# A change to a kernel

A Trainium2 kernel in raw Bass. Each change is traced through the code before it is run; then its result is given, and at the end why.

## The inputs

From the reference program:

~~~python
D_MODEL = 1024
BATCH = 1
SEQ = 256
DEPTH = 2
D_MIX = D_MODEL
SSD_INNER = D_MIX // 2
SSD_HEAD_DIM = 64
SSD_HEADS = SSD_INNER // SSD_HEAD_DIM
SSD_GROUPS = 2
SSD_STATE = 128
SSD_CONV = 4
SSD_CHUNK = 128
SSD_XBC = SSD_INNER + 2 * SSD_GROUPS * SSD_STATE
POOL_WIDTH = D_MIX // 4
POOL_GROUPS = 4
POOL_GROUP_DIM = POOL_WIDTH // POOL_GROUPS
ATTN_WIDTH = D_MIX - SSD_INNER - POOL_WIDTH
ATTN_HEAD_DIM = 64
ATTN_HEADS = ATTN_WIDTH // ATTN_HEAD_DIM
ROPE_DIM = ATTN_HEAD_DIM // 4
ROPE_THETA = 500000.0
MOBA_BLOCK = 256
MOBA_TOPK = 3
MOBA_QCHUNK = 64
D_FF = 2816
RMS_EPS = 1e-6
OFF_Z = 0
OFF_XBC = OFF_Z + SSD_INNER
OFF_DT = OFF_XBC + SSD_XBC
OFF_POOL = OFF_DT + SSD_HEADS
OFF_Q = OFF_POOL + POOL_WIDTH
OFF_K = OFF_Q + ATTN_WIDTH
OFF_V = OFF_K + ATTN_WIDTH
IN_COLS = OFF_V + ATTN_WIDTH
GRID_W = 64
CTX_LEN = 256
HEAD_DIM = 64
N_HEADS_A = 8
N_KV_A = 2
N_HEADS_B = 8
N_KV_B = 2
G_A = N_HEADS_A // N_KV_A
G_B = N_HEADS_B // N_KV_B
QA = N_HEADS_A * HEAD_DIM
def setup_inputs(seed=0):
    out = dict(first_inputs(seed))
    for name, value in second_inputs(seed + 1).items():
        if name != "x":
            out[name + "_2"] = value
    return out
def setup_inputs(seed=0):
    import zlib
    import numpy as np
    out = dict(_drawn_inputs(seed))
    spreads = {}
    factors = {'conv_b': 4.274,
     'ctx_2': 6.201,
     'ada_b_2': 4.182,
     'norm1_g_2': 3.318,
     'norm2_g_2': 3.616,
     'qnorm_a_2': 8.0,
     'knorm_a_2': 8.0,
     'qnorm_b_2': 8.0,
     'knorm_b_2': 8.0,
     'sink_b_2': 8.0}
    for name, (base, spread) in spreads.items():
        noise = np.random.default_rng([zlib.crc32(name.encode()), seed]).standard_normal(out[name].shape)
        drawn = base * np.exp(spread * noise) if base else spread * noise
        out[name] = jnp.asarray(drawn.astype(out[name].dtype))
    for name, factor in factors.items():
        out[name] = (out[name] * factor).astype(out[name].dtype)
    return out
~~~

## The kernel

This version passes the check below. Parts that the changes do not touch are left out, as marked.

~~~python
from contextlib import ExitStack, contextmanager
import numpy as np
import concourse.bass as bass
from concourse import mybir
F32 = mybir.dt.float32
F32R = mybir.dt.float32r
ACT = mybir.ActivationFunctionType
ALU = mybir.AluOpType
AX = mybir.AxisListType.X
P = 128
S = 256
NT = S // P
D = 1024
KD = D // P
DEPTH = 2
# ... lines 16 to 18 left out
FC = 256
FB = FC // P
N1 = F1 // FC
NX = FE // FC
NM = NE * NX
GC = 512
PIECE = 2048
EPS = 1e-6
NEG = -1e30
SSD_IN, HEADS, HP = 512, 8, 64
# ... lines 29 to 32 left out
NWIDE = NE - len(CAPS)
SLOTS = sum(CAPS)
OFFS = tuple(sum(CAPS[:i]) for i in range(len(CAPS)))
LAST = NE - 1
PLAIN = OFFS[-1]
RAWS = 4
ADA = 6 * D
AC = ADA // (2 * 8)
PER_TURN = {'act_ff1': {'a_done': 2,
# ... lines 42 to 56 left out
 'act_ffn': {'a_done': 2,
             'a_free': 2,
             'd_free': 2,
             'gu0': 2,
             'raw0': 32,
# ... lines 62 to 91 stand in the diff
             'ada_in1': 16,
             'ada_sum': 2,
# ... lines 94 to 98 left out
 'dve_ff2': {'ada_bias0': 16,
# ... lines 100 to 104 left out
             'hi': 6,
             'ht_hi': 2,
# ... lines 107 to 222 stand in the diff
        self.count = {}
# ... lines 224 to 227 left out
        for turn, label in self.loops:
# ... lines 229 to 233 left out
    def loop(self, engine, label, turns, start=0):
        before = dict(self.count)
        with engine.Fori(start, start + turns) as i:
            self.loops.append((i - start if start else i, label))
            yield i
            self.loops.pop()
        per = {k: v - before.get(k, 0) for k, v in self.count.items() if v != before.get(k, 0)}
        PER_TURN_SEEN[label] = per
        for k, v in per.items():
            self.count[k] = before.get(k, 0) + v * turns
# ... lines 244 to 265 left out
def build(nc, T, out, mods):
    ctx = ExitStack()
    with ctx:
# ... lines 269 to 276 left out
        sem = Sems()
# ... lines 278 to 280 left out
        x_hi, x_lo = sb("x_hi", [P, KD, S], F32R), sb("x_lo", [P, KD, S], F32R)
        ht_hi, ht_lo = sb("ht_hi", [P, FB, S], F32R), sb("ht_lo", [P, FB, S], F32R)
        res = sb("res", [P, NT, D])
        xn = sb("xn", [P, NT, D])
        gbc = sb("gbc", [P, D])
        gcol = sb("gcol", [P, 4, KD])
        sg = sb("sg", [P, NT, FC])
        hb = sb("hb", [P, NT, FC])
        st = sb("st", [P, 2, NT])
        ident = sb("ident", [P, P])
        epsc = sb("epsc", [P, 2])
        small = sb("small", [P, 256])
# ... lines 293 to 296 left out
        mod = sb("mod", [P, KD, S])
        cmask = sb("cmask", [P, 2 * P])
        qmask = sb("qmask", [P, 3 * P])
        rcnt = sb("rcnt", [P, 2, S])
# ... lines 301 to 318 left out
        psum = ctx.enter_context(nc.psum_tensor("psum", [P, 8, 512], F32))
        Y = psum[:, 0:4, :].rearrange("p (t h) n -> p t (h n)", t=NT)
        TB, MB = psum[:, 6, :], psum[:, 7, :]
        def f(ap):
            return ap.bitcast(F32)
# ... lines 324 to 339 left out
        arg = [area(1024, 4, 384), mod[:].rearrange("p k s -> p (k s)")[:, 0:1536].rearrange("p (h n) -> p h n", n=384)]
        cT = mod
        xdt = area(3104, NT, SSD_IN)
# ... lines 343 to 345 left out
        qkT = area(6688, 4, S)
        prob = [area(7712, 384), area(5152, 384)]
        pT = [area(8096, 384), area(5536, 384)]
# ... lines 349 to 355 left out
        dtc = small[:, 52:68].rearrange("p (t h) -> p t h", h=8)
        nacs = small[:, 68:84].rearrange("p (t h) -> p t h", h=8)
        qstat = small[:, 84:108].rearrange("p (c h t) -> p c h t", c=3, t=NT)
        rope = sb("rope", [P, NT, 16])
# ... lines 360 to 390 left out
        before, count_to = rpart(0, P), rpart(P, P)
# ... lines 392 to 425 left out
        def colsof(row):
            return row.rearrange("(k p) -> p k", p=P)
# ... lines 428 to 431 left out
        def _(sp):
# ... lines 433 to 438 left out
            def plain(w, c0, n):
                v = kview(w)
                for j in range(2):
                    dst = raw[:, j, 0:4 * n].rearrange("p (k n) -> p k n", n=n)
                    piece(j, v[:, 4 * j:4 * j + 4, bass.ds(c0, n)], dst)
            def gate_up(wg, wu, c0):
                for j, w in enumerate((wg, wu)):
                    piece(j, kview(w)[:, :, bass.ds(c0, FC)],
                          raw[:, j, :].rearrange("p (k n) -> p k n", n=FC))
# ... lines 448 to 456 stand in the diff
                        down(wd, i * FC)
                else:
                    sp.wait_ge(sem["res_ready"], seen("res_ready", ada[2] * NT))
                    sp.sem_inc(sem["sp_past_wait"], 1)
                    with seen.loop(sp, label, 4) as i:
                        for q in range(2):
                            sp.wait_ge(sem[f"ada_acc{q}"], seen(f"ada_acc{q}"))
                            sp.sem_inc(sem["sp_past_wait"], 1)
                            sp.dma_start(adaw[:, q], kview(ada[0])[:, :, bass.ds(i * 2 * AC + (ada[1] * 8 + q) * AC, AC)]
                                         ).then_inc(sem[f"ada_in{q}"], 16)
                            gate_up(wg, wu, i * 2 * FC + (2 + q) * FC)
                            down(wd, i * 2 * FC + q * FC)
# ... lines 469 to 483 stand in the diff
                    for j in range(2):
                        if c == 0:
                            sp.wait_ge(sem[f"split{j}"], seen(f"split{j}"))
                        else:
                            sp.wait_ge(sem[f"ctx_used{j}"], seen(f"ctx_used{j}"))
                        sp.sem_inc(sem["sp_past_wait"], 1)
# ... lines 490 to 492 left out
                for j in range(2):
# ... lines 494 to 507 stand in the diff
                plain(T["attn_w_out_2"][0], c * GC, GC)
            ffn("sp_ffn", T["ffn_w_gate_2"][0], T["ffn_w_up_2"][0], T["ffn_w_down_2"][0],
# ... lines 510 to 520 left out
            for n, (what, c) in enumerate(PIECES):
# ... lines 522 to 526 left out
                to, arrived = raws[n % RAWS], sem[f"m_raw{n % RAWS}"]
# ... lines 528 to 538 left out
        def _(pool):
# ... lines 540 to 544 left out
            def load(dst, src, name="consts"):
                pool.dma_start(dst, src, allow_slow_non_contiguous=True).then_inc(sem[name], 16)
            nc.gpsimd.memset(uw[0][:], 0.0).then_inc(sem["pool_zero"], 1)
            nc.gpsimd.memset(uw[1][:], 0.0).then_inc(sem["pool_zero"], 1)
            nc.gpsimd.memset(poolw[:], 0.0).then_inc(sem["pool_zero"], 1)
            nc.gpsimd.memset(gcol[:], 0.0).then_inc(sem["pool_zero"], 1)
            nc.gpsimd.memset(epsc[:, 0:1], EPS).then_inc(sem["pool_zero"], 1)
# ... lines 552 to 564 stand in the diff
                    for q in range(2):
                        pool.wait_ge(sem["ada_row"], seen("ada_bias_free"))
# ... lines 567 to 570 left out
                        pool.wait_ge(sem["ada_row"], seen("ada_row"))
# ... lines 572 to 576 left out
            def link(ins):
                ins.then_inc(sem["pool_step"], 1)
                pool.wait_ge(sem["pool_step"], seen("pool_step"))
            def gains_in():
                pool.wait_ge(sem["x_lo"], seen("x_lo", KD))
                pool.sem_inc(sem["pool_past_wait"], 1)
            def columns(cols):
                gains_in()
                for n, (i, src) in enumerate(cols):
                    pool.dma_start(gcol[:, i, 0:src.shape[1]], src, allow_slow_non_contiguous=True).then_inc(sem["gain"], 16)
            def row(src):
                pool.wait_ge(sem["res_ready"], seen("res_ready", NT))
                pool.sem_inc(sem["pool_past_wait"], 1)
                pool.dma_start(gbc[:], bc(src)).then_inc(sem["gain_row"], 16)
            def pool_branch(l):
                W = T["pool_w"][l]
                pool.wait_ge(sem["uq_out"], seen("uq_out"))
# ... lines 594 to 596 left out
                src, dst = a, b
                link(nc.gpsimd.tensor_copy(um[:], a[:, :, PAD:n]))
                for g in range(4):
# ... lines 600 to 606 left out
                    src, dst = dst, src
                nc.gpsimd.tensor_tensor(um[:], pm[:], um[:], ALU.subtract).then_inc(sem["pooled"], 1)
            def mixer_loads(l):
                for dst, src in [(convw, T["conv_w"][l].rearrange("j (c p) -> p j c", p=P)),
                                 (convb, T["conv_b"][l].rearrange("(c p) -> p c", p=P)),
                                 (dskip, bc(T["d_skip"][l])), (dtb, T["dt_bias"][l].unsqueeze(1)),
                                 (alog, T["a_log"][l].unsqueeze(1))] + [
# ... lines 614 to 621 stand in the diff
                columns([(0, colsof(T["mix_norm_pre"][l]))])
                row(T["mix_norm_post"][l])
                for c in range(2):
                    pool.dma_start(crow[c], T["ada_b_2"][0][bass.ds(l * D + c * GC, GC)].unsqueeze(0)).then_inc(sem["ctx_bias"], 16)
                pool_branch(l)
                for c in range(2):
                    pool.wait_ge(sem["ctx_row"], seen("ctx_row"))
                    pool.sem_inc(sem["pool_past_wait"], 1)
                    pool.dma_start(M[0, 0, bass.ds(l * D + c * GC, GC)].unsqueeze(0), crow[c]).then_inc(sem["ctx_stored"], 16)
# ... lines 631 to 633 left out
                nc.gpsimd.memset(gcol[:, 0, 6:8], 1.0).then_inc(sem["gain_one"], 1)
# ... lines 635 to 637 left out
                pool.wait_ge(sem["ctx_stored"], seen("ctx_stored", 32))
# ... lines 639 to 665 left out
        def _(pe):
            seen = Seen()
            seen.count.update({"split0": 1, "split1": 1, "split2": 1, "x_lo": 8, "ada_acc0": 1, "ada_acc1": 1})
            pe.sem_inc(sem["a_done"], 2)
# ... lines 670 to 675 left out
            def keep_busy(bank, n):
                for _ in range(n):
                    pe.matmul(bank[:, 0:P], ident[:], ident[:], start=True, stop=True)
            def split_in():
                for j in range(2):
                    pe.wait_ge(sem[f"split{j}"], seen(f"split{j}"))
            def wview(n):
                b = par[0]
                return [w[:, b, :, 0:4 * n].rearrange("p j (k n) -> p j k n", n=n) for w in (a_hi, a_lo)]
            fresh = [False]
            def x_in(k):
                if fresh[0]:
                    pe.wait_ge(sem["x_lo"], seen("x_lo"))
                    fresh[0] = k < KD - 1
            def plain_tok(outs, n, c0=0, w=None, last=True, rows=False):
                w = w or n
                wh, wl = wview(n)
                for t in range(NT):
# ... lines 694 to 699 left out
                        ins.then_inc(sem["y0"], 1)
                if last:
                    ins.then_inc(sem["a_done"], 1)
# ... lines 703 to 714 left out
                    ins.then_inc(sem["a_done"], 1)
# ... lines 716 to 718 left out
            def gate_up():
                split_in()
                b = par[0]
                for t in range(NT):
                    for k in range(KD):
                        x_in(k)
                        wh, wl = (w[:, b, :, k * FC:(k + 1) * FC] for w in (a_hi, a_lo))
                        ins = mm3(psum[:, 4 + t, :].rearrange("p (a n) -> p a n", n=FC),
                                  x_hi[:, k, t * P:(t + 1) * P], x_lo[:, k, t * P:(t + 1) * P],
                                  wh, wl, k == 0, k == KD - 1)
                    ins.then_inc(sem["a_done"] if t else sem["gu0"], 1)
                par[0] ^= 1
# ... lines 731 to 733 left out
                    pe.wait_ge(sem["d_half"], seen("d_half"))
                else:
                    pe.wait_ge(sem["split2"], seen("split2"))
                pe.wait_ge(sem["ht"], seen("ht"))
# ... lines 738 to 741 left out
                        pe.wait_ge(sem["split2"], seen("split2"))
# ... lines 743 to 746 left out
                        ins.then_inc(sem["y0"], 1)
# ... lines 748 to 753 left out
                ins.then_inc(sem["t_psum"], 1)
            def column_sum(q):
                pe.wait_ge(sem[f"ada_acc{q}"], seen(f"ada_acc{q}"))
                pe.matmul(MB[0:1, 0:AC], ones[:], adaa[:, q, :], start=True, stop=True).then_inc(sem["ada_sum"], 1)
            def ffn(label, n, ada=False):
                gate_up(); turn_hidden()
                gate_up(); down(True, False)
                if ada:
                    column_sum(0)
                turn_hidden()
                with seen.loop(pe, label, (n - 3) // 2 - ada):
                    for q in range(2):
                        gate_up(); down(False, False)
                        if ada:
                            column_sum(1 - q)
                        turn_hidden()
                if ada:
                    gate_up(); down(False, False); column_sum(1); turn_hidden()
                    gate_up(); down(False, False); turn_hidden()
                for _ in range(1 + (n - 3) % 2):
                    gate_up(); down(False, False); turn_hidden()
                down(False, True)
# ... lines 776 to 854 left out
            def moe_spread(r):
                rows = summed(r)
                pe.wait_ge(sem["m_yc"], r - NWIDE + 1)
                for t in range(NT):
                    to = spread[0:rows, r - NWIDE, t * P:(t + 1) * P]
# ... lines 860 to 864 left out
            def moe_turn(c):
                wide, r, j = ORDER[c]
                to = psum[:, banks_of(c)[0], :]
# ... lines 868 to 878 left out
            def moe():
                moe_route()
                for c in range(NM):
# ... lines 882 to 884 left out
                    if c in SPREAD:
                        moe_spread(SPREAD[c])
                    moe_turn(c)
                moe_down(NM - 1)
            def to_x(busy=0, after=5):
                keep_busy(TB, busy)
                for t in range(NT):
                    pe.wait_ge(sem["xn_ready"], seen("xn_ready"))
                    for k in range(KD):
                        if t and k == KD // 2:
                            pe.wait_ge(sem["xn_ready"], seen("xn_ready"))
                        ins = pe.transpose(psum[:, k // 2, (k % 2) * S + t * P:(k % 2) * S + (t + 1) * P],
                                           xn[:, t, k * P:(k + 1) * P], ident[:])
                        if t and k % 2:
                            ins.then_inc(sem["xt_psum"], 1)
                keep_busy(TB, after)
                fresh[0] = True
            def event(name):
                pe.wait_ge(sem[name], seen(name))
            def mixer():
                split_in(); plain_tr([MB[0:8, 0:S]], 8)
                split_in(); plain_tr(halves((4, 5)), GC)
# ... lines 907 to 917 left out
                ins.then_inc(sem["dt_psum"], 1)
# ... lines 919 to 937 left out
                    ins.then_inc(sem["acs_psum"], 1)
# ... lines 939 to 945 left out
                    ins.then_inc(sem["ssd_psum"], 1)
# ... lines 947 to 952 left out
                ins.then_inc(sem["cb_psum"], 1)
# ... lines 954 to 957 left out
                ins.then_inc(sem["xs_psum"], 1)
# ... lines 959 to 969 left out
                ins.then_inc(sem["qk_psum"], 1)
                ssd(1)
                event("pooled")
                pe.wait_ge(sem["mix_par"], seen("mix_par", 16 * 9))
# ... lines 974 to 977 left out
                ins.then_inc(sem["pool_psum"], 1)
# ... lines 979 to 984 left out
                    ins.then_inc(sem["scores"], 1)
                event("pool_out")
                for h in range(5):
# ... lines 988 to 991 left out
                        ins.then_inc(sem["pT_psum"], 1)
                    if h:
# ... lines 994 to 996 left out
                        pe.matmul(MB[:, 256 + o:320 + o], p[:, P:2 * P], v[:, 0], start=True, stop=False)
                        ins = pe.matmul(MB[:, 256 + o:320 + o], p[:, 2 * P:3 * P], v[:, 1], start=False, stop=True)
                        ins.then_inc(sem["pv_psum"], 1)
                event("ctx_row")
                to_x(5)
# ... lines 1002 to 1013 stand in the diff
                    event("heads_out")
                split_in(); plain_tok([psum[:, b + t, :] for t in range(NT)], GC)
# ... lines 1016 to 1033 left out
            def scores(p):
# ... lines 1035 to 1057 left out
            for p in range(PAIRS):
# ... lines 1059 to 1064 left out
                for v in range(2):
# ... lines 1066 to 1068 left out
                    for j in range(4):
                        ins = pe.transpose(psum[:, 4 + v, j * P:(j + 1) * P], prob2[p % 2][:, v, j * P:(j + 1) * P], ident[:])
                    ins.then_inc(sem["pT2_psum"], 1)
            pe.wait_ge(sem["pT2"], 2 * PAIRS)
            values(PAIRS - 2); values(PAIRS - 1)
            fresh[0] = True
            for c in range(2):
                split_in(); plain_tok([psum[:, 2 * t + c, :] for t in range(NT)], GC, rows=c == 1)
            to_x(20); ffn("pe_ffn", N1)
            to_x(30)
            for c, b in enumerate((4, 2, 0, 6, 4, 2)):
                if c >= 4:
                    event("conv_free")
                split_in(); plain_tr(halves((b, b + 1)), GC)
            fresh[0] = True
            for c in range(2):
                split_in(); plain_tok([psum[:, 2 * t + c, :] for t in range(NT)], GC, rows=c == 1)
            to_x(14)
            split_in(); plain_tok([MB[:, t * NE:(t + 1) * NE] for t in range(NT)], NE)
            moe()
        @block.scalar
        def _(act):
# ... lines 1091 to 1093 left out
            def go(*a, **k):
                return nc.scalar.activation(*a, **k)
            def link(ins):
                ins.then_inc(sem["act_step"], 1)
                act.wait_ge(sem["act_step"], seen("act_step"))
            def event(name):
                act.wait_ge(sem[name], seen(name))
            def unit():
                act.wait_ge(sem["a_done"], seen("a_done"))
# ... lines 1103 to 1106 left out
                    act.wait_ge(sem["a_done"], seen("a_free"))
                act.wait_ge(sem[f"raw{j}"], seen(f"raw{j}", 16))
                go(a_hi[:, par[0], j, 0:n], raw[:, j, 0:n], ACT.Copy).then_inc(sem["hi"], 1)
                par[0] ^= j
            def split_a(n=PIECE):
                split_piece(0, n)
                split_piece(1, n)
            def split_d():
                act.wait_ge(sem["d_done"], seen("d_free"))
                act.wait_ge(sem["raw2"], seen("raw2", 16))
                go(d_hi[:], raw[:, 2, :], ACT.Copy).then_inc(sem["hi"], 1)
            def hidden_hi():
                event("t_psum")
                go(ht_hi[:].rearrange("p b s -> p (b s)"), TB, ACT.Copy).then_inc(sem["ht_hi"], 1)
            def period(u, ahead):
                if u:
                    hidden_hi()
                if ahead:
                    split_a(ahead)
                event("gu0")
                go(sg[:, 0, :], psum[:, 4, 0:FC], ACT.Silu).then_inc(sem["sg0"], 1)
                if u:
# ... lines 1129 to 1142 stand in the diff
                hidden_hi()
                go(d_hi[:, D:2 * D], raw[:, 2, D:2 * D], ACT.Copy).then_inc(sem["hi"], 1)
                table(ACT.Sqrt)
            def table(func):
                c = 1 + (ACT.Sqrt, ACT.Silu, ACT.Exp).index(func)
                go(warm[:, c:c + 1], warm[:, 0:1], func)
# ... lines 1149 to 1163 stand in the diff
                else:
                    unit()
            def ffn_done(n):
                def wait(t):
                    if t == 0:
                        event("y0")
# ... lines 1170 to 1182 stand in the diff
                    for c in range(c0, c0 + 4):
# ... lines 1184 to 1186 left out
                act.wait_ge(sem["mix_par"], seen("mix_par", 16 * 9))
# ... lines 1188 to 1191 left out
                go(dts[:, 3 * S:3 * S + 1], alog, ACT.Exp).then_inc(sem["soft"], 1)
                split_a(4 * GC)
                unit()
                go(xT[:, 4:8, CPAD:CPAD + S], psum[:, 4:6, :].rearrange("p b (h s) -> p (b h) s", s=S), ACT.Copy).then_inc(sem["bc_out"], 1)
                split_a(4 * GC)
                unit()
                go(xT[:, 0:4, CPAD:CPAD + S], psum[:, 0:2, :].rearrange("p b (h s) -> p (b h) s", s=S), ACT.Copy).then_inc(sem["xs_out"], 1)
# ... lines 1199 to 1201 left out
                go(uw[0][:, :, PAD:PAD + S], psum[:, 2, :].rearrange("p (c s) -> p c s", s=S), ACT.Copy).then_inc(sem["uq_out"], 1)
# ... lines 1203 to 1207 left out
                go(qk[:, :, 256:512], kv[:, :, 0:256], ACT.Copy).then_inc(sem["kv_out"], 1)
                conv_out("xs", 0)
                unit()
                go(zs, psum[:, 0:2, :], ACT.Silu).then_inc(sem["z_out"], 1)
                for g in range(2):
                    event("arg")
                    go(arg[g], arg[g], ACT.Exp).then_inc(sem["decay"], 1)
                event("qk_psum")
                go(qkT, psum[:, 2:4, :].rearrange("p b (h s) -> p (b h) s", s=S), ACT.Copy).then_inc(sem["qkT"], 1)
                event("pool_psum")
                go(xn[:, :, 512:768], MB.rearrange("p (t n) -> p t n", t=NT), ACT.Copy).then_inc(sem["pool_out"], 1)
# ... lines 1219 to 1229 left out
                    ins.then_inc(sem["probs"], 1)
                def pT_out(h):
                    event("pT_psum")
                    go(pT[h % 2], psum[:, h, 0:384], ACT.Copy).then_inc(sem["pT"], 1)
# ... lines 1234 to 1237 left out
                pT_out(2); pT_out(3)
# ... lines 1239 to 1268 stand in the diff
            for t in range(NT):
# ... lines 1270 to 1309 left out
            def exps(p):
                act.wait_ge(sem["amax2"], p + 1)
                h = heads_of(p)
                for v in range(2):
                    n = 2 * p + v
                    go(prob2[p % 2][:, v, :], psum[:, 2 * (p % 2) + v, :], ACT.Exp, scale=rms[:, h][:, v:v + 1], bias=sm2[:, 1, n:n + 1],
                       accum_out=sm2[:, 2, n:n + 1]).then_inc(sem["probs2"], 1)
# ... lines 1317 to 1350 left out
            unit()
# ... lines 1352 to 1358 stand in the diff
                    split_a()
# ... lines 1360 to 1377 left out
            def hi(n):
                what, c = PIECES[n]
                act.wait_ge(sem[f"m_raw{n % RAWS}"], 16 * (n // RAWS + 1))
                if what < 2:
                    if c > 1:
                        act.wait_ge(sem["m_half"], HALVES[c - 1])
                    to = a_hi[:, c % 2, what, :]
                else:
# ... lines 1386 to 1389 left out
                    to = down_hi[c % 2][:]
                go(to, raws[n % RAWS], ACT.Copy).then_inc(sem["m_hi"], 1)
            def gathered(k):
                act.wait_ge(sem["m_xg"], k + 1)
                bank = k % 4
                go(xg_hi[:, k, :], psum[:, bank, 0:PLAIN], ACT.Identity, bias=gcol[:, 1, k:k + 1],
                   scale=gcol[:, 3, k:k + 1])
# ... lines 1397 to 1456 left out
        def _(dve):
# ... lines 1458 to 1470 left out
            def link(ins):
                ins.then_inc(sem["dve_step"], 1)
                dve.wait_ge(sem["dve_step"], seen("dve_step"))
            def event(name, n=1):
                dve.wait_ge(sem[name], seen(name, n))
# ... lines 1476 to 1484 left out
            def split_a(n=PIECE):
                split_piece(0, n)
                split_piece(1, n)
# ... lines 1488 to 1501 left out
            def period(u, ahead, scale=None, ada=None):
# ... lines 1503 to 1509 left out
                if ada is not None:
# ... lines 1511 to 1519 left out
                    ins.then_inc(sem[f"ada_acc{ada}"], 1)
                hidden(1, scale)
                if ada is not None:
# ... lines 1523 to 1537 stand in the diff
                event("hi")
                V.tensor_tensor(d_lo[:, D:2 * D], raw[:, 2, D:2 * D], f(d_hi[:, D:2 * D]), ALU.subtract).then_inc(sem["split2"], 1)
                unit_skip(n)
            def pre_norm(src=lambda t: res[:, t, :]):
                for t in range(NT):
                    event("root")
                    link(V.reciprocal(st[:, 1, t:t + 1], st[:, 1, t:t + 1]))
                    for c in (slice(0, D),) if t == 0 else (slice(0, D // 2), slice(D // 2, D)):
                        V.tensor_scalar(xn[:, t, c], src(t)[:, c], st[:, 1, t:t + 1], None, ALU.mult).then_inc(sem["xn_ready"], 1)
            def to_x(n_gain=1, extra=None):
                event("gain", 16 * n_gain)
                if extra:
                    event(extra)
                V.scalar_tensor_tensor(gcol[:, 3, :], gcol[:, 2, :], 1.0, gcol[:, 0, :], ALU.add, ALU.mult).then_inc(sem["scale"], 1)
# ... lines 1552 to 1561 stand in the diff
                    event("y0")
                else:
                    unit()
            def ffn_done(n):
                def wait(t):
                    if t == 0:
                        event("y0")
                    else:
                        dve.wait_ge(sem["d_done"], seen("y_done", n))
                return wait
            def post_norm(wait, normed=True):
                event("gain_row", 16)
# ... lines 1574 to 1586 stand in the diff
                a, b = dts[:, 0:S], dts[:, S:2 * S]
# ... lines 1588 to 1595 left out
                def taps(name, c0):
                    for j in range(4):
                        for c in range(c0, c0 + 4):
                            src = xT[:, c, j:j + S]
# ... lines 1600 to 1668 left out
                scale = 64.0 ** -0.5
# ... lines 1670 to 1697 left out
                V.tensor_copy(mark(), epsc[:, 0:1]).then_inc(sem["xn_ready"], 3)
                to_x(2, "gain_one")
                split_a()
# ... lines 1701 to 1720 stand in the diff
                return V.tensor_tensor(x, x, rms[:, c:c + n].unsqueeze(2).broadcast_to([P, n, 64]), ALU.mult)
# ... lines 1722 to 1733 left out
            def turned_q(y):
                event("q_gained")
# ... lines 1736 to 1742 stand in the diff
            V.tensor_scalar(nsink, nsink, -1.0, None, ALU.mult)
            V.tensor_copy(band_r[:], band[:])
            V.tensor_copy(ident_r, ident[:]).then_inc(sem["band_r"], 1)
# ... lines 1746 to 1794 left out
            def normed(p):
# ... lines 1796 to 1827 left out
            unit_skip()
# ... lines 1829 to 1835 stand in the diff
            V.memset(zT[:, :, S + 1:S + 2], 0.0)
# ... lines 1837 to 2034 left out
def kernel(**inputs):
# ... lines 2036 to 2044 left out
    T = {}
    for name, a in arrays.items():
        T[name] = nc.dram_tensor(f"in_{name}", a.shape, F32, kind="ExternalInput").ap()
# ... lines 2048 to 2052 left out
~~~

## The check

Each version is built for the chip and then run in the instruction-level simulator with its race detector on. The run must end, and the outputs must be finite and agree with the reference within bounds. A version can fail by a data race, a semaphore race, a deadlock, NaN or inf, wrong values, a read of memory that it has not written, or a refusal by the build. The simulator fills memory that was never written with NaN and refuses most reads of bytes that still belong to an earlier tile.

## Change 1, to the kernel above

~~~diff
--- before.py
+++ after.py
@@ -62,30 +62,6 @@
              'raw1': 32,
              'raw2': 32,
              't_psum': 2},
- 'act_layer': {'a_done': 30,
-               'a_free': 30,
-               'act_step': 16,
-               'amax': 4,
-               'arg': 2,
-               'ctx_stored': 32,
-               'd_free': 22,
-               'gated': 1,
-               'gu0': 22,
-               'mix_par': 144,
-               'pT_psum': 4,
-               'pool_psum': 1,
-               'qk_psum': 1,
-               'raw0': 512,
-               'raw1': 512,
-               'raw2': 352,
-               'res_ready': 6,
-               'scale': 4,
-               't_psum': 22,
-               'taps_bc': 1,
-               'taps_xs': 1,
-               'xt_psum': 16,
-               'y0': 3,
-               'y_done': 22},
  'dve_ff1': {'ada_bias0': 16,
              'ada_bias1': 16,
              'ada_in0': 16,
@@ -107,116 +83,14 @@
              'sg0': 2,
              'sg1': 2},
  'dve_ffn': {'hi': 6, 'ht_hi': 2, 'sg0': 2, 'sg1': 2},
- 'dve_layer': {'a_done': 30,
-               'acs_psum': 2,
-               'ada_bias0': 128,
-               'ada_bias1': 128,
-               'ada_in0': 128,
-               'ada_in1': 128,
-               'ada_sum': 16,
-               'bc_out': 1,
-               'cb_psum': 1,
-               'ctx_bias': 32,
-               'ctx_used1': 2,
-               'decay': 2,
-               'dt_psum': 1,
-               'dve_step': 186,
-               'gain': 80,
-               'gain_one': 1,
-               'gain_row': 48,
-               'hi': 84,
-               'ht_hi': 22,
-               'kv_out': 1,
-               'mix_par': 144,
-               'pT_psum': 4,
-               'pool_out': 1,
-               'probs': 4,
-               'pv_psum': 4,
-               'root': 14,
-               'scores': 4,
-               'sg0': 22,
-               'sg1': 22,
-               'silu_c': 1,
-               'soft': 1,
-               'ssd_psum': 2,
-               'x_hi': 32,
-               'xs_out': 1,
-               'xs_psum': 1,
-               'y0': 3,
-               'y_done': 22},
- 'pe_ff1': {'ada_acc0': 1,
-            'ada_acc1': 1,
-            'h0': 2,
-            'h1': 2,
-            'ht': 2,
-            'split0': 2,
-            'split1': 2,
-            'split2': 2},
- 'pe_ff2': {'ada_acc0': 1,
-            'ada_acc1': 1,
-            'h0': 2,
-            'h1': 2,
-            'ht': 2,
-            'split0': 2,
-            'split1': 2,
-            'split2': 2},
+ 'pe_ff1': {'ada_acc0': 1, 'ada_acc1': 1, 'h0': 2, 'h1': 2, 'ht': 2, 'split0': 2, 'split1': 2, 'split2': 2},
+ 'pe_ff2': {'ada_acc0': 1, 'ada_acc1': 1, 'h0': 2, 'h1': 2, 'ht': 2, 'split0': 2, 'split1': 2, 'split2': 2},
  'pe_ffn': {'h0': 2, 'h1': 2, 'ht': 2, 'split0': 2, 'split1': 2, 'split2': 2},
- 'pe_layer': {'acs_rows': 1,
-              'ada_acc0': 8,
-              'ada_acc1': 8,
-              'arg': 2,
-              'bc_out': 1,
-              'conv_bc': 1,
-              'conv_xs': 1,
-              'ctx_row': 2,
-              'd_half': 2,
-              'dtc': 1,
-              'h0': 22,
-              'h1': 22,
-              'ht': 22,
-              'kv_out': 1,
-              'mix_par': 144,
-              'pT': 4,
-              'pool_out': 1,
-              'pooled': 1,
-              'probs': 4,
-              'qkT': 1,
-              'raw0': 512,
-              'raw1': 512,
-              'roped': 1,
-              'seg': 2,
-              'split0': 30,
-              'split1': 30,
-              'split2': 22,
-              'uq_out': 1,
-              'x_lo': 32,
-              'xdt': 1,
-              'xn_ready': 12,
-              'xs_out': 1,
-              'z_out': 1},
  'pool_ada1': {'ada_bias_free': 2, 'ada_row': 2, 'ada_stored0': 16, 'ada_stored1': 16},
  'pool_ada2': {'ada_bias_free': 2, 'ada_row': 2, 'ada_stored0': 16, 'ada_stored1': 16},
- 'pool_layer': {'ada_bias_free': 16,
-                'ada_row': 16,
-                'ada_stored0': 128,
-                'ada_stored1': 128,
-                'ctx_row': 2,
-                'ctx_stored': 32,
-                'pool_step': 9,
-                'res_ready': 6,
-                'uq_out': 1,
-                'x_lo': 32},
  'sp_ff1': {'ada_acc0': 1, 'ada_acc1': 1, 'split0': 2, 'split1': 2, 'split2': 2},
  'sp_ff2': {'ada_acc0': 1, 'ada_acc1': 1, 'split0': 2, 'split1': 2, 'split2': 2},
- 'sp_ffn': {'split0': 1, 'split1': 1, 'split2': 1},
- 'sp_layer': {'ada_acc0': 8,
-              'ada_acc1': 8,
-              'ctx_used0': 2,
-              'ctx_used1': 2,
-              'res_ready': 6,
-              'split0': 30,
-              'split1': 30,
-              'split2': 22}}
+ 'sp_ffn': {'split0': 1, 'split1': 1, 'split2': 1}}
 PER_TURN_SEEN = {}
 class Seen:
     def __init__(self):
@@ -448,9 +322,10 @@
             def down(wd, c0):
                 piece(2, wd[bass.ds(c0, FC), :].rearrange("(b p) n -> p b n", p=P),
                       raw[:, 2, :].rearrange("p (b n) -> p b n", n=D))
-            def ffn(label, wg, wu, wd, after=(), ada=None):
-                gate_up(wg, wu, 0)
-                gate_up(wg, wu, FC)
+            def ffn(label, wg, wu, wd, after, ada=None, loaded=False):
+                if not loaded:
+                    gate_up(wg, wu, 0)
+                    gate_up(wg, wu, FC)
                 if ada is None:
                     with seen.loop(sp, label, N1 - 2) as i:
                         gate_up(wg, wu, i * FC + 2 * FC)
@@ -469,15 +344,14 @@
                     gate_up(wg, wu, (N1 - 1) * FC)
                     down(wd, (N1 - 3) * FC)
                 for n in (N1 - 2, N1 - 1):
-                    if after:
-                        after[n - N1 + 2]()
+                    after[n - N1 + 2]()
                     down(wd, n * FC)
             def layer(l):
                 W = {k: T[k][l] for k in ("ff1_w_gate", "ff1_w_up", "ff1_w_down", "w_in", "w_out",
                                           "ff2_w_gate", "ff2_w_up", "ff2_w_down")}
                 ffn("sp_ff1", W["ff1_w_gate"], W["ff1_w_up"], W["ff1_w_down"],
                     [lambda: plain(W["w_in"], *IN_UNITS[0]), lambda: plain(W["w_in"], *IN_UNITS[1])],
-                    ada=(T["ada_w_2"][l], 0, 1))
+                    ada=(T["ada_w_2"][l], 0, 1), loaded=l > 0)
                 for u in IN_UNITS[2:]:
                     plain(W["w_in"], *u)
                 for c in range(2):
@@ -494,14 +368,17 @@
                     piece(j, kview(W["w_out"])[:, 4 * j:4 * j + 4, 0:GC],
                           raw[:, j, :].rearrange("p (k n) -> p k n", n=GC), f"ctx_used{j}")
                 plain(W["w_out"], GC, GC)
-                ffn("sp_ff2", W["ff2_w_gate"], W["ff2_w_up"], W["ff2_w_down"],
-                    ada=(T["ada_w_2"][l], 1, 2))
+                if l + 1 < DEPTH:
+                    first = [lambda: gate_up(T["ff1_w_gate"][l + 1], T["ff1_w_up"][l + 1], 0),
+                             lambda: gate_up(T["ff1_w_gate"][l + 1], T["ff1_w_up"][l + 1], FC)]
+                else:
+                    first = [lambda: plain(T["attn_w_in_2"][0], 0, GC), lambda: plain(T["attn_w_in_2"][0], GC, GC)]
+                ffn("sp_ff2", W["ff2_w_gate"], W["ff2_w_up"], W["ff2_w_down"], first, ada=(T["ada_w_2"][l], 1, 2))
             sp.dma_start(res[:], T["x"][0].rearrange("(t p) n -> p t n", p=P)).then_inc(sem["x_in"], 16)
-            with seen.loop(sp, "sp_layer", DEPTH) as l:
+            for l in range(DEPTH):
                 layer(l)
             wi = T["attn_w_in_2"][0]
-            for c in range(3):
-                plain(wi, c * GC, GC)
+            plain(wi, 2 * GC, GC)
             plain(wi, 512, 256)
             plain(wi, 1280, 256)
             for c in range(2):
@@ -552,13 +429,14 @@
             nc.gpsimd.memset(epsc[:, 1:2], 4 * EPS).then_inc(sem["pool_zero"], 1)
             nc.gpsimd.memset(ones[:], 1.0).then_inc(sem["pool_zero"], 1)
             nc.gpsimd.memset(warm[:], 1.0).then_inc(sem["pool_zero"], 1)
-            CONSTS = [(ident[:], T["c_ident"]), (cmask[:, 0:S], T["c_cmask"]), (qmask[:], T["c_qmask"]),
-                      (rope[:], T["c_rope"]), (rcnt[:], T["c_rcnt"]),
-                      (small[:, 128:136], colsof(T["c_ctx_2"])), (small[:, 136:144], colsof(T["c_2"][0]))]
+            CONSTS = [(small[:, 128:136], colsof(T["c_ctx_2"])), (small[:, 136:144], colsof(T["c_2"][0])),
+                      (cmask[:, 0:S], T["c_cmask"]), (qmask[:], T["c_qmask"]), (rope[:], T["c_rope"]), (rcnt[:], T["c_rcnt"])]
+            load(ident[:], T["c_ident"], "ident_in")
+            pool.wait_ge(sem["pool_zero"], 8)
+            pool.dma_start(gcol[:, 0, 0:KD], colsof(T["ff1_norm_pre"][0]), allow_slow_non_contiguous=True).then_inc(sem["gain"], 16)
             for dst, src in CONSTS:
                 load(dst, src)
             pool.wait_ge(sem["consts"], 16 * len(CONSTS))
-            pool.wait_ge(sem["pool_zero"], 8)
             pool.sem_inc(sem["consts_in"], 1)
             def modulation(l, label, half):
                 with seen.loop(pool, label, 4) as i:
@@ -614,8 +492,11 @@
                                  (poolw[64 * (g % 2):64 * (g % 2) + 64, g // 2, 64 * (g % 2):64 * (g % 2) + 64],
                                   T["pool_w"][l, g]) for g in range(4)]:
                     pool.dma_start(dst, src, allow_slow_non_contiguous=True).then_inc(sem["mix_par"], 16)
-            with seen.loop(pool, "pool_layer", DEPTH) as l:
-                columns([(0, colsof(T["ff1_norm_pre"][l]))])
+            for l in range(DEPTH):
+                if l == 0:
+                    gains_in()
+                else:
+                    columns([(0, colsof(T["ff1_norm_pre"][l]))])
                 row(T["ff1_norm_post"][l])
                 mixer_loads(l)
                 modulation(l, "pool_ada1", 0)
@@ -1002,12 +883,12 @@
                 for c in range(2):
                     split_in()
                     plain_tok([psum[:, 2 * t + c, :] for t in range(NT)], GC, rows=c == 1)
-            event("consts_in")
+            pe.wait_ge(sem["ident_in"], 16)
             pe.wait_ge(sem["pool_zero"], 8)
-            with seen.loop(pe, "pe_layer", DEPTH):
+            for l in range(DEPTH):
                 to_x(); ffn("pe_ff1", N1, True)
-                to_x(30); mixer()
-                to_x(20); ffn("pe_ff2", N1, True); keep_busy(TB, 30)
+                to_x(16); mixer()
+                to_x(12); ffn("pe_ff2", N1, True); keep_busy(TB, 16)
             to_x()
             for n, b in enumerate((4, 6, 4)):
                 if n == 2:
@@ -1129,14 +1010,15 @@
                     split_d()
                 unit()
                 go(sg[:, 1, :], psum[:, 5, 0:FC], ACT.Silu).then_inc(sem["sg1"], 1)
-            def ffn(label, n, nxt):
-                period(0, PIECE)
+            def ffn(label, n, nxt, split=False):
+                period(0, None if split else PIECE)
                 with seen.loop(act, label, (n - 2) // 2):
                     for _ in range(2):
                         period(1, PIECE)
                 if n % 2:
                     period(1, PIECE)
                 period(1, nxt)
+                split_a()
                 act.wait_ge(sem["d_done"], seen("d_free"))
                 act.wait_ge(sem["raw2"], seen("raw2", 16))
                 go(d_hi[:, 0:D], raw[:, 2, 0:D], ACT.Copy).then_inc(sem["hi"], 1)
@@ -1149,15 +1031,17 @@
             def root(t, width, double):
                 go(st[:, 1, t:t + 1], st[:, 0, t:t + 1], ACT.Sqrt, scale=(4.0 if double else 1.0) / width,
                    bias=epsc[:, 1:2] if double else epsc[:, 0:1]).then_inc(sem["root"], 1)
-            def norm_rows(src, wait, double=False):
+            squared = mod[:].rearrange("p k s -> p (k s)")[:, 0:D]
+            def norm_rows(src, wait, double=False, to=lambda t: xn[:, t, :], done="act_step"):
                 for t in range(NT):
                     wait(t)
-                    link(go(xn[:, t, :], src(t), ACT.Square, accum_out=st[:, 0, t:t + 1]))
+                    go(to(t), src(t), ACT.Square, accum_out=st[:, 0, t:t + 1]).then_inc(sem[done], 1)
+                    act.wait_ge(sem[done], seen(done))
                     root(t, D, double)
             def pre_norm(src=lambda t: res[:, t, :], wait=lambda t: event("res_ready")):
                 norm_rows(src, wait)
             def post_norm(wait, double=False):
-                norm_rows(lambda t: Y[:, t, :], wait, double)
+                norm_rows(lambda t: Y[:, t, :], wait, double, lambda t: squared, "y_squared")
             def rows_done(t):
                 if t == 0:
                     event("y0")
@@ -1170,13 +1054,16 @@
                     else:
                         act.wait_ge(sem["d_done"], seen("y_done", n))
                 return wait
-            def to_x():
+            def to_x(shifted=True):
                 event("scale")
                 for k in range(KD):
                     if k % 2 == 0:
                         event("xt_psum")
-                    go(x_hi[:, k, :], psum[:, k // 2, (k % 2) * S:(k % 2) * S + S], ACT.Identity,
-                       bias=gcol[:, 1, k:k + 1], scale=gcol[:, 3, k:k + 1]).then_inc(sem["x_hi"], 1)
+                    both = dict(bias=gcol[:, 1, k:k + 1], scale=gcol[:, 3, k:k + 1])
+                    ins = go(x_hi[:, k, :], psum[:, k // 2, (k % 2) * S:(k % 2) * S + S], ACT.Identity, **both)
+                    if shifted and k % 2:
+                        ins = go(mod[:, k, :], psum[:, k // 2, (k % 2) * S:(k % 2) * S + S], ACT.Identity, **both)
+                    ins.then_inc(sem["x_hi"], 1)
             def mixer():
                 def conv_out(name, c0):
                     event(f"taps_{name}")
@@ -1239,30 +1126,29 @@
                 for t in range(NT):
                     root(t, SSD_IN, False)
                 act.wait_ge(sem["ctx_stored"], seen("ctx_stored", 32))
-                to_x()
+                to_x(False)
                 split_a()
             act.wait_ge(sem["pool_zero"], 8)
             table(ACT.Sqrt)
-            split_a()
-            with seen.loop(act, "act_layer", DEPTH):
-                pre_norm(); to_x()
+            for l in range(DEPTH):
+                pre_norm()
+                if l == 0:
+                    split_a()
+                to_x(False)
                 act.wait_ge(sem["consts_in"], 1)
                 go(cs[:].rearrange("p k r -> p r k"), small[:, 128:144].rearrange("p (r k) -> p r k", k=KD), ACT.Silu).then_inc(sem["silu_c"], 1)
-                ffn("act_ff1", N1, 4 * 8)
-                split_a(4 * GC)
+                ffn("act_ff1", N1, 4 * 8, l > 0)
                 post_norm(ffn_done(N1), True)
-                pre_norm(); to_x(); mixer()
+                pre_norm(); to_x(False); mixer()
                 unit()
                 split_a()
                 post_norm(rows_done)
-                pre_norm(); to_x(); table(ACT.Silu); ffn("act_ff2", N1, None)
-                split_a()
+                pre_norm(); to_x(False); table(ACT.Silu); ffn("act_ff2", N1, PIECE)
                 post_norm(ffn_done(N1), True)
             q5 = qq.rearrange("p t (y g v d) -> p t y v g d", y=2, v=2, d=64)
             def heads(ap):
                 return ap.rearrange("p (g d) -> p g d", d=64)
             pre_norm(); to_x()
-            split_a()
             act.wait_ge(sem["ctx_in"], 16)
             pre_norm(lambda t: ctxr[:, t, :], lambda t: None)
             unit()
@@ -1352,7 +1238,6 @@
             split_a()
             unit()
             pre_norm(); to_x(); table(ACT.Silu); ffn("act_ffn", N1, PIECE)
-            split_a()
             pre_norm(); to_x()
             for half in range(2):
                 if half:
@@ -1523,15 +1408,16 @@
                     event("ada_sum")
                     event(f"ada_bias{ada}", 16)
                     V.tensor_tensor(adar[:, ada, :], MB[0:1, 0:AC], adar[:, ada, :], ALU.add).then_inc(sem["ada_row"], 1)
-            def ffn(label, n, nxt, scale=None, ada=False):
+            def ffn(label, n, nxt, scale=None, ada=False, split=False):
                 s = scale or (lambda u: None)
-                period(0, PIECE, s(0))
+                period(0, None if split else PIECE, s(0))
                 with seen.loop(dve, label, (n - 2) // 2) as i:
                     for q in range(2):
                         period(1, PIECE, s(i * 2 + (1 + q)), q if ada else None)
                 if n % 2:
                     period(1, PIECE, s(n - 2))
                 period(1, nxt, s(n - 1))
+                split_a()
                 event("hi")
                 V.tensor_tensor(d_lo[:, 0:D], raw[:, 2, 0:D], f(d_hi[:, 0:D]), ALU.subtract).then_inc(sem["d_half"], 1)
                 hidden_lo()
@@ -1552,10 +1438,13 @@
                 for pair in range(KD // 2):
                     event("x_hi", 2)
                     for k in (2 * pair, 2 * pair + 1):
-                        V.tensor_scalar(mod[:, k, :], psum[:, k // 2, (k % 2) * S:(k % 2) * S + S], gcol[:, 3, k:k + 1],
-                                        gcol[:, 1, k:k + 1], ALU.mult, ALU.add).then_inc(sem["dve_step"], 1)
-                    for k in (2 * pair, 2 * pair + 1):
-                        event("dve_step")
+                        of = psum[:, k // 2, (k % 2) * S:(k % 2) * S + S]
+                        if n_gain < 3:
+                            V.scalar_tensor_tensor(x_lo[:, k, :], of, gcol[:, 3, k:k + 1], f(x_hi[:, k, :]),
+                                                   ALU.mult, ALU.subtract).then_inc(sem["x_lo"], 1)
+                            continue
+                        if k % 2 == 0:
+                            link(V.tensor_scalar(mod[:, k, :], of, gcol[:, 3, k:k + 1], gcol[:, 1, k:k + 1], ALU.mult, ALU.add))
                         V.tensor_tensor(x_lo[:, k, :], mod[:, k, :], f(x_hi[:, k, :]), ALU.subtract).then_inc(sem["x_lo"], 1)
             def rows_done(t):
                 if t == 0:
@@ -1574,13 +1463,15 @@
                 for t in range(NT):
                     wait(t)
                     if normed:
+                        event("y_squared")
+                    link(V.tensor_tensor(xn[:, t, :], Y[:, t, :], gbc[:], ALU.mult))
+                    if normed:
                         event("root")
                         link(V.reciprocal(st[:, 1, t:t + 1], st[:, 1, t:t + 1]))
-                        ins = V.scalar_tensor_tensor(xn[:, t, :], Y[:, t, :], st[:, 1, t:t + 1], gbc[:], ALU.mult, ALU.mult)
+                        ins = V.scalar_tensor_tensor(res[:, t, :], xn[:, t, :], st[:, 1, t:t + 1], res[:, t, :], ALU.mult, ALU.add)
                     else:
-                        ins = V.tensor_tensor(xn[:, t, :], Y[:, t, :], gbc[:], ALU.mult)
-                    link(ins)
-                    V.tensor_tensor(res[:, t, :], res[:, t, :], xn[:, t, :], ALU.add).then_inc(sem["res_ready"], 1)
+                        ins = V.tensor_tensor(res[:, t, :], res[:, t, :], xn[:, t, :], ALU.add)
+                    ins.then_inc(sem["res_ready"], 1)
             def mixer():
                 event("mix_par", 16 * 9)
                 event("soft")
@@ -1701,20 +1592,20 @@
             dve.wait_ge(sem["x_in"], 16)
             V.tensor_copy(mark(), res[:, 0, 0:1]).then_inc(sem["res_ready"], NT)
             dve.wait_ge(sem["pool_zero"], 8)
-            split_a()
-            with seen.loop(dve, "dve_layer", DEPTH):
-                pre_norm(); to_x()
+            for l in range(DEPTH):
+                pre_norm()
+                if l == 0:
+                    split_a()
+                to_x()
                 dve.wait_ge(sem["consts_in"], 1)
                 event("silu_c")
-                ffn("dve_ff1", N1, 4 * 8, ada=True)
-                split_a(4 * GC)
+                ffn("dve_ff1", N1, 4 * 8, ada=True, split=l > 0)
                 post_norm(ffn_done(N1))
                 pre_norm(); to_x(); mixer()
                 unit_skip()
                 split_a()
                 post_norm(rows_done)
-                pre_norm(); to_x(); ffn("dve_ff2", N1, None, ada=True)
-                split_a()
+                pre_norm(); to_x(); ffn("dve_ff2", N1, PIECE, ada=True)
                 post_norm(ffn_done(N1))
             def scaled(x, n, c):
                 x = x.rearrange("p t (h d) -> p (t h) d", d=64)
@@ -1736,7 +1627,6 @@
                 for t in range(NT):
                     link(turned(qq[:, t, y * 512:(y + 1) * 512], t, 8))
             pre_norm(); to_x(3)
-            split_a()
             pre_norm(lambda t: ctxr[:, t, :])
             event("att_in", 16 * 10)
             split_a()
@@ -1829,7 +1719,6 @@
             split_a()
             post_norm(rows_done, False)
             pre_norm(); to_x(3); ffn("dve_ffn", N1, PIECE)
-            split_a()
             post_norm(ffn_done(N1), False)
             pre_norm(); to_x(3)
             V.memset(zT[:, :, 0:1], 0.0)
~~~

### Trace

1. Hunks in order.
   - The `*_layer` tables go.
   - SP `ffn` gains `loaded` and a required `after`, and ff2 now prefetches the next consumer's two weight units into raw0/raw1.
   - SP, Pool, PE, ACT and DVE layer loops become Python loops.
   - Pool: ident gets its own semaphore `ident_in`, `CONSTS` shrinks to 6, and the first `gcol` load moves ahead.
   - PE waits `ident_in`, with fewer `keep_busy`.
   - ACT/DVE `ffn`: `split_a()` moves before the last down split, and `split` skips one.
   - ACT `norm_rows`: post-norm squares go to `squared` (mod, columns 0 to 1023) with `y_squared`.
   - `to_x`: ACT writes odd `mod` columns; DVE uses one fused op when `n_gain < 3`.
   - `post_norm` on DVE: product first, then a fused scale and add.

2. Do SP's weights come in the order the splitters use? N1 = 2816/256 = 11. SP ff2 issues gate_up 0, 1, then 4 turns of two (gate_up 2..9, down 0..7), gate_up 10 with down 8, then `after[0]`, down 9, `after[1]`, down 10. ACT has split unit 0 earlier; `period(0, PIECE)` takes 1, 4x2 periods take 2..9, the odd period takes 10, `period(1, nxt)` takes `after[0]`, and `split_a()` takes `after[1]`. That is 13 units on both sides. DVE has the same count.

3. Layer 1 ff1: units 0 and 1 are split by the end of ff2, SP has `loaded=True`, ACT/DVE take `period(0, None ...)`, and no `split_a` runs since `l == 0` is false. Its loop starts at unit 2, matching SP. After layer 1, `first` holds attention units c0 and c1; SP keeps only `plain(wi, 2 * GC, GC)` of the three, and both engines drop the `split_a()` after `to_x`. For ff1, nxt = 32 is the 8-column unit, and `split_a()` means 2048 = 4*GC. For the last ffn the trailing `split_a()` merely moves inside.

4. Can the moved split deadlock? `after[1]` sits behind down 9 in SP's queue. Down 9 needs split2 of down 8, done in period 9. Its a slot was unit 10's, and the last period's `unit()` has already waited for that `a_done`. Down 10 needs split2 of down 9, done in period 10 before ACT's trailing part. ACT increments `hi` for two pieces, then two halves of d; DVE consumes `split_a`, then `event("hi")` twice. Nothing in the new split depends on down 10, so no cycle forms.

5. Are hard counts on raw0 (PE's 512 per layer, 32 DMAs) upset? The order on raw0 and raw1 is the same as before; only the interleaving with raw2 moves. Cumulative values at the context pieces stay. The nested ff labels run twice with the same delta per turn, so their table entries still hold.

6. SP's `res_ready` waits: layer 0 wants 2 and 6, layer 1 ff1 wants 8. Increments are 2 at start, then 4, 6, 8 after each post norm. Value 8 comes from ff2's post norm, whose downs are all issued by then. Static `T["ada_w_2"][1]` is in bounds, since the register-indexed form reached row 1.

7. Pool start. Are the memsets finished before the early gain load? uw x2, poolw, gcol, epsc x2, ones, warm make 8, and `pool.wait_ge(sem["pool_zero"], 8)` precedes the DMA. Gain still gets one 16 for the first `to_x`; `gains_in()` keeps the count of `x_lo`. PE reads ident after `ident_in` reaches 16, the full DMA count. It reads none of the other arrays in `CONSTS`; DVE, which does, waits for `consts_in` before ff1.

8. Start of ACT and DVE: ACT squares, roots, splits, then waits scale; DVE waits root, splits after `hi`, then gives scale. The order is the same on both, so neither blocks the other.

9. Post norm, PSUM banks. Y[t] is banks 2t, 2t+1. DVE does `event("y_squared")` before reading Y[t]; ACT may then read banks 2, 3 while DVE reads 0, 1. Different banks do not collide under the Trainium skill's PSUM page. ACT's second Square overwrites `squared` after its own wait. DVE's product is linked before the fused op, and the reciprocal is linked too. The value is Y*g*r + res, same as before. `xn` was written by ACT at that point; DVE now writes it alone, after y0, so PE's transposes of it are over. ACT's next Square into `xn` waits for `res_ready`, attached to the op that reads `xn`.

10. Is `mod` free for `squared`? arg[1] aliases mod in the mixer. Its readers precede the mixer's output path through DVE and PE to y0. The mixer's own DVE writes to mod follow the `y_squared` waits. The context use of `mod` comes after the layers, and those later post norms are `normed=False` without ACT squares.

11. `to_x` with n_gain below 3: x_lo = psum*gcol3 - x_hi drops gcol1, while ACT still adds it to x_hi. Is gcol1 zero? It is zeroed by the memset, and visible layer loads go to index 0. The mixer's second gain load is left out; its count of 2 with `gain_one` fits gains only, but that line is not visible. The calls with 3 keep the shift.

12. `to_x(3)`: ACT at odd k writes x_hi, then mod, and increments once on the latter. Does that cover x_hi? The Trainium skill's PSUM page calls ScalarE's queue strict FIFO, and an engine-attached update fires on completion. That supports queue order but does not by itself state that the earlier write has landed; `go(xg_hi...)` carries no increment either, yet its follow-up is left out. Count is 2 per pair, so `event("x_hi", 2)` comes after both columns' PSUM reads, and DVE's read of the even column meets no ACT read of that bank. Even mod is written by DVE under `link`, odd by ACT. Earlier readers of odd mod precede the `xn_ready` that PE waits for before `xt_psum`.

13. Does PE start early on banks 0 to 3? The first unit after each `to_x` writes MB or banks 4 and up and waits all eight `x_lo`; each new `x_lo` is attached to the op after or including the PSUM read. Operands are legal: one PSUM input, SBUF for the rest.

14. Weighing: prefetch counts, a slots, PSUM banks and the new semaphore all close. The riskiest new access is the x_hi write at odd k with its increment on the following mod write, resting on ScalarE finishing in queue order; next is the unseen gcol1 load in the mixer. Neither shows a fault in the printed lines. The forecast is that the version passes.

Verdict before the run: it passes the check (chance of passing: 83 in 100).

### Result

The version failed with a data race.

~~~text
PsumBankConflict: PSUM bank conflict (core 0): PE WRITE(psum) and the earlier DVE READ(psum) both use PSUM bank 0, partitions 0-31, and nothing orders them: the earlier instruction is DVE instruction #295 and engine PE is only synchronized with DVE instructions through #294.
Prior Instruction I-18848 : DVE TensorScalarPtr out=[dt.float32r@x_lo_set+256:[[2048, 128], [1, 256]]] in=[dt.float32@psum_set+256:[[4096, 128], [1, 256]], dt.float32@gcol_set+25:[[32, 128], [1, 1]], dt.float32@x_hi_set+256:[[2048, 128], [1, 256]]] op0=AluOpType.mult reverse0=False op1=AluOpType.subtract reverse1=False apply_transpose=False is_tensor_scalar_addr=False is_scalar_tensor_tensor=True is_tensor_tensor_scan=False negate_second_output=False  update:S[x_lo]++1
Current Instruction I-4054 :  PE Matmult wait:S[x_lo]>=25 out=[dt.float32@psum_set:[[4096, 128], [1, 512]]] in=[dt.float32r@a_hi_set+4096:[[8192, 128], [1, 512]], dt.float32r@x_hi_set:[[2048, 128], [1, 128]]] start_tensor_calc=True stop_tensor_calc=False tile_size=(128, 128) tile_position=(0, 0) 
~~~

## Trying a fix

PE's Matmult, which waits for `x_lo` at 25, writes bank 0. The earlier access is DVE #295, the fused op for k = 1, which reads bank 0 from column 256. PE is ordered only through #294. After the `to_x(5)` in the mixer, `plain_tok([psum[:, 2 * t + c, :] ...` starts in bank 0, and `x_in(0)` asks for a single count. Before the change both DVE reads of a pair went into `mod` before either `x_lo` increment. The fused op in the `n_gain < 3` branch reads PSUM itself and increments after each column, so k = 0 frees a bank that k = 1 still reads. PE's write to the bank must follow both reads of the pair, so here both counts are made to follow the second read. The fused branch is the place: the `n_gain` of 3 path already finishes the pair's PSUM reads before its first `x_lo`.

~~~diff
--- before.py
+++ after.py
@@ -1441,6 +1441,8 @@
                         of = psum[:, k // 2, (k % 2) * S:(k % 2) * S + S]
                         if n_gain < 3:
-                            V.scalar_tensor_tensor(x_lo[:, k, :], of, gcol[:, 3, k:k + 1], f(x_hi[:, k, :]),
-                                                   ALU.mult, ALU.subtract).then_inc(sem["x_lo"], 1)
+                            ins = V.scalar_tensor_tensor(x_lo[:, k, :], of, gcol[:, 3, k:k + 1], f(x_hi[:, k, :]),
+                                                         ALU.mult, ALU.subtract)
+                            if k % 2:
+                                ins.then_inc(sem["x_lo"], 2)
                             continue
                         if k % 2 == 0:
~~~

The wait for 25 now passes only after the odd column's op, when both reads of bank 0 are over; later banks are written after all eight counts. The total stays 8 per `to_x`. The even op carries no increment and rests on DVE order, as the `band_r` copy does, and `xn_ready` already rises by 3 at once. Attention and later `to_x(3)` code may not have run yet, so a hidden second fault is the main risk. Chance of passing: 78 in 100.

The patched version passed the check.

The run confirms that both counts after the odd column's op close the conflict, and that nothing hidden behind it fails the check; the patched version was not run on a chip. This is a cure that keeps the fused op. It gives up PE's start on k = 0 alone after every `to_x` with `n_gain < 3`, also before `gate_up`, whose banks 4 and 5 did not need that. No other printed place needs mending.

## Why change 1 failed

An increment attached to a DVE op covers that op and those before it in DVE's queue, not the next one. A TensorE write to a bank and a DVE read of that bank on the same 32-partition quadrant must be ordered, whichever columns they touch. Here the write, 512 columns wide, also covers the columns that the read for k = 1 still needs. The old order of the ops kept the two apart: both `tensor_scalar` reads of a pair stood in DVE's queue before the first `tensor_tensor` that carried an `x_lo` increment. The first `dve_step` wait covered only the read for k = 0.

A chip would be exposed too (not run): the Trainium skill's PSUM page says such a TensorE write beside a VectorE read raises `PSUM_COLLISION`, with mostly wrong reads.

The trace in hindsight. Step 13 went wrong. It says "The first unit after each `to_x` writes MB or banks 4 and up and waits all eight `x_lo`". The mixer's output `to_x` is followed by `plain_tok([psum[:, 2 * t + c, :] for t in range(NT)], GC, rows=c == 1)`, printed as context in the diff. With t = 0 and c = 0 that is bank 0.

The second half is false as well. `x_in(k)` waits for one more `x_lo` at each k, so the first matmul can start after one increment, even in `gate_up`; there banks 4 and 5 keep it clear of DVE's reads.

The step also counted it enough that each `x_lo` follows its own PSUM read. The index `psum[:, k // 2, (k % 2) * S:...]` puts two columns in one bank, so the partner's read mattered. Setting the old loop, with both `tensor_scalar` reads ahead of the first `x_lo` increment, beside `x_in` would have shown the gap. Step 14 is wrong with it where it lists the PSUM banks among what closes.

To carry over. When a PSUM read moves into the op that carries a per-block increment, check every write by another engine that reuses the bank: it must be ordered after the reads of all blocks in that bank on the quadrants it writes, not only of the block it consumes.
